# Per-slice signalling of the first modulated activation h_t between ScalarE, VectorE and TensorE

A Trainium2 kernel in raw Bass, reviewed for correctness before it was run.

## The reference

~~~python
import jax, jax.numpy as jnp
from jax import lax
import numpy as np
D_MODEL = 1024
BATCH = 1
SEQ = 128
DEPTH = 1
DEC_BATCH = 1
DEC_SEQ = 256
PAST_LEN = 128
GRID_W = 64
N_HEADS_A = 8
HEAD_DIM_A = 64
D_ATT = N_HEADS_A * HEAD_DIM_A
KH_MAX = 8
KW = 16
Q_BLOCK = 128
D_RNN = 512
N_RG_BLOCKS = 8
RG_BLOCK = D_RNN // N_RG_BLOCKS
CONV_W = 4
CONV_PAD = (2, 1)
RG_C = 8.0
N_EXPERTS = 64
TOP_K = 8
N_GROUPS = 8
TOPK_GROUP = 4
D_EXPERT = 256
D_SHARED = 256
ROUTED_SCALE = 2.5
N_MOD = 6
EPS = 1e-6
NEG = -1e30
D_IN = 3 * D_ATT + 2 * D_RNN + 2 * D_MODEL
SPLITS = (D_ATT, 2 * D_ATT, 3 * D_ATT, 3 * D_ATT + D_RNN, 3 * D_ATT + 2 * D_RNN, 3 * D_ATT + 2 * D_RNN + D_MODEL)
kernel_name = "hybrid_natten_rglru_moe_diffusion_step"
def rmsnorm(x, g):
    xf = x.astype(jnp.float32)
    y = xf * lax.rsqrt(jnp.mean(xf * xf, axis=-1, keepdims=True) + EPS)
    return (y * g.astype(jnp.float32)).astype(x.dtype)
def adaln(cvec, w, b):
    m = jax.nn.silu(cvec) @ w + b
    return m.reshape(cvec.shape[0], N_MOD, D_MODEL)
def modulate(h, m, i):
    return h * (1.0 + m[:, i + 1][:, None, :]) + m[:, i][:, None, :]
def dwconv(x, w, b):
    y = lax.conv_general_dilated(x, w[:, None, :], window_strides=(1,), padding=[CONV_PAD],
                                 dimension_numbers=('NWC', 'WIO', 'NWC'), feature_group_count=D_RNN)
    return y + b
def _lin_combine(e1, e2):
    a1, b1 = e1
    a2, b2 = e2
    return a1 * a2, a2 * b1 + b2
def rglru(xc, wa, ba, wx, bx, lam, h0, reverse):
    B, T, _ = xc.shape
    xb = xc.reshape(B, T, N_RG_BLOCKS, RG_BLOCK)
    r = jax.nn.sigmoid((jnp.einsum('btnd,nde->btne', xb, wa).reshape(B, T, D_RNN) + ba).astype(jnp.float32))
    i = jax.nn.sigmoid((jnp.einsum('btnd,nde->btne', xb, wx).reshape(B, T, D_RNN) + bx).astype(jnp.float32))
    log_a = -RG_C * r * jax.nn.softplus(-lam.astype(jnp.float32))
    a = jnp.exp(log_a)
    u = jnp.sqrt(jnp.maximum(1.0 - jnp.exp(2.0 * log_a), 0.0)) * (i * xc.astype(jnp.float32))
    if reverse:
        a, u = jnp.flip(a, 1), jnp.flip(u, 1)
    a_cum, u_cum = lax.associative_scan(_lin_combine, (a, u), axis=1)
    h = a_cum * h0.astype(jnp.float32)[:, None, :] + u_cum
    h_last = h[:, -1]
    if reverse:
        h = jnp.flip(h, 1)
    return h.astype(xc.dtype), h_last.astype(xc.dtype)
def rg_branch(xr, yg, conv_w, conv_b, rg_wa, rg_ba, rg_wx, rg_bx, rg_lam, h0_f, h0_b):
    xc = dwconv(xr, conv_w, conv_b)
    hf, hf_last = rglru(xc, rg_wa[0], rg_ba[0], rg_wx[0], rg_bx[0], rg_lam[0], h0_f, False)
    hb, hb_last = rglru(xc, rg_wa[1], rg_ba[1], rg_wx[1], rg_bx[1], rg_lam[1], h0_b, True)
    return (hf + hb) * jax.nn.gelu(yg), hf_last, hb_last
def merge(o_a, o_b, ga, gb, w_pa, w_pb, w_out):
    return (jax.nn.sigmoid(ga) * (o_a @ w_pa) + jax.nn.sigmoid(gb) * (o_b @ w_pb)) @ w_out
def ctx_attention(q, k, v):
    B, S, H, dh = q.shape
    nb = S // Q_BLOCK
    qb = q.reshape(B, nb, Q_BLOCK, H, dh).transpose(1, 0, 2, 3, 4)
    scale = HEAD_DIM_A ** -0.5
    def block(qi):
        s = jnp.einsum('bqhd,bshd->bhqs', qi, k).astype(jnp.float32) * scale
        p = jax.nn.softmax(s, axis=-1).astype(v.dtype)
        return jnp.einsum('bhqs,bshd->bqhd', p, v)
    o = lax.map(block, qb)
    return o.transpose(1, 0, 2, 3, 4).reshape(B, S, H * dh)
def na_attention(q, k, v, k_ctx, v_ctx, rpb):
    B, T, H, dh = q.shape
    rows = T // GRID_W
    kh = min(KH_MAX, rows)
    qg = q.reshape(B, rows, GRID_W, H, dh)
    kg = k.reshape(B, rows, GRID_W, H, dh)
    vg = v.reshape(B, rows, GRID_W, H, dh)
    r = jnp.arange(rows)
    row_idx = jnp.clip(r - kh // 2, 0, rows - kh)[:, None] + jnp.arange(kh)[None, :]
    k_rows = kg[:, row_idx]
    v_rows = vg[:, row_idx]
    w = jnp.arange(GRID_W)
    col_start = jnp.clip(w - KW // 2, 0, GRID_W - KW)
    col_in = (w[None, :] >= col_start[:, None]) & (w[None, :] < col_start[:, None] + KW)
    drow = row_idx - r[:, None] + (KH_MAX - 1)
    dcol = jnp.clip(w[None, :] - w[:, None], -(KW - 1), KW - 1) + (KW - 1)
    bias = rpb[:, drow[:, None, :, None], dcol[None, :, None, :]]
    scale = HEAD_DIM_A ** -0.5
    s_loc = jnp.einsum('brwhd,brjkhd->bhrwjk', qg, k_rows).astype(jnp.float32) * scale + bias[None].astype(jnp.float32)
    s_loc = jnp.where(col_in[:, None, :], s_loc, NEG)
    s_ctx = jnp.einsum('brwhd,bshd->bhrws', qg, k_ctx).astype(jnp.float32) * scale
    n_loc = kh * GRID_W
    s = jnp.concatenate([s_loc.reshape(B, H, rows, GRID_W, n_loc), s_ctx], axis=-1)
    p = jax.nn.softmax(s, axis=-1).astype(v.dtype)
    p_loc = p[..., :n_loc].reshape(B, H, rows, GRID_W, kh, GRID_W)
    p_ctx = p[..., n_loc:]
    o = jnp.einsum('bhrwjk,brjkhd->brwhd', p_loc, v_rows) + jnp.einsum('bhrws,bshd->brwhd', p_ctx, v_ctx)
    return o.reshape(B, T, H * dh)
def mixer_context(h, w_in, conv_w, conv_b, rg_wa, rg_ba, rg_wx, rg_bx, rg_lam, w_pa, w_pb, w_out):
    B, S, _ = h.shape
    q, k, v, xr, yg, ga, gb = jnp.split(h @ w_in, SPLITS, axis=-1)
    q = q.reshape(B, S, N_HEADS_A, HEAD_DIM_A)
    k = k.reshape(B, S, N_HEADS_A, HEAD_DIM_A)
    v = v.reshape(B, S, N_HEADS_A, HEAD_DIM_A)
    o_a = ctx_attention(q, k, v)
    h0 = jnp.zeros((B, D_RNN), h.dtype)
    o_b, hf, hb = rg_branch(xr, yg, conv_w, conv_b, rg_wa, rg_ba, rg_wx, rg_bx, rg_lam, h0, h0)
    return merge(o_a, o_b, ga, gb, w_pa, w_pb, w_out), k, v, hf, hb
def mixer_latent(h, k_ctx, v_ctx, h0_f, h0_b, rpb, w_in, conv_w, conv_b, rg_wa, rg_ba, rg_wx, rg_bx, rg_lam, w_pa, w_pb, w_out):
    B, T, _ = h.shape
    q, k, v, xr, yg, ga, gb = jnp.split(h @ w_in, SPLITS, axis=-1)
    q = q.reshape(B, T, N_HEADS_A, HEAD_DIM_A)
    k = k.reshape(B, T, N_HEADS_A, HEAD_DIM_A)
    v = v.reshape(B, T, N_HEADS_A, HEAD_DIM_A)
    o_a = na_attention(q, k, v, k_ctx, v_ctx, rpb)
    o_b, _, _ = rg_branch(xr, yg, conv_w, conv_b, rg_wa, rg_ba, rg_wx, rg_bx, rg_lam, h0_f, h0_b)
    return merge(o_a, o_b, ga, gb, w_pa, w_pb, w_out)
def moe(h, w_router, b_router, w_gate_e, w_up_e, w_down_e, w_gate_s, w_up_s, w_down_s):
    B, T, D = h.shape
    t = h.reshape(B * T, D)
    n = t.shape[0]
    s = jax.nn.sigmoid((t @ w_router).astype(jnp.float32))
    sb = s + b_router.astype(jnp.float32)
    grp = sb.reshape(n, N_GROUPS, N_EXPERTS // N_GROUPS)
    gscore = lax.top_k(grp, 2)[0].sum(-1)
    _, gidx = lax.top_k(gscore, TOPK_GROUP)
    gmask = jax.nn.one_hot(gidx, N_GROUPS, dtype=jnp.float32).sum(1) > 0
    emask = jnp.repeat(gmask, N_EXPERTS // N_GROUPS, axis=1)
    _, idx = lax.top_k(jnp.where(emask, sb, NEG), TOP_K)
    wk = jnp.take_along_axis(s, idx, axis=-1)
    wk = wk / jnp.sum(wk, axis=-1, keepdims=True) * ROUTED_SCALE
    gates = jnp.einsum('nk,nke->ne', wk, jax.nn.one_hot(idx, N_EXPERTS, dtype=jnp.float32)).astype(t.dtype)
    act = jax.nn.silu(jnp.einsum('nd,edf->nef', t, w_gate_e)) * jnp.einsum('nd,edf->nef', t, w_up_e) * gates[:, :, None]
    routed = jnp.einsum('nef,efd->nd', act, w_down_e)
    shared = (jax.nn.silu(t @ w_gate_s) * (t @ w_up_s)) @ w_down_s
    return (routed + shared).reshape(B, T, D)
def setup_inputs(seed: int = 0) -> dict:
    key = jax.random.key(seed)
    ks = jax.random.split(key, 40)
    def nrm(k, shape, scale):
        return jax.random.normal(k, shape, jnp.float32) * scale
    u = jax.random.uniform(ks[20], (DEPTH, 2, D_RNN), jnp.float32, minval=0.9, maxval=0.999)
    a0 = u ** (1.0 / RG_C)
    rg_lam = jnp.log(a0) - jnp.log1p(-a0)
    return {
        "x_prompt": nrm(ks[0], (BATCH, SEQ, D_MODEL), 1.0),
        "x_sample": nrm(ks[1], (DEC_BATCH, DEC_SEQ, D_MODEL), 1.0),
        "cache_k": nrm(ks[2], (DEC_BATCH, DEPTH, PAST_LEN, N_HEADS_A, HEAD_DIM_A), 1.0),
        "cache_v": nrm(ks[3], (DEC_BATCH, DEPTH, PAST_LEN, N_HEADS_A, HEAD_DIM_A), 1.0),
        "state_h_fwd": nrm(ks[4], (DEC_BATCH, DEPTH, D_RNN), 0.5),
        "state_h_bwd": nrm(ks[5], (DEC_BATCH, DEPTH, D_RNN), 0.5),
        "c": nrm(ks[6], (DEC_BATCH, D_MODEL), 1.0),
        "c_ctx": nrm(ks[7], (D_MODEL,), 1.0),
        "norm1_g": 1.0 + nrm(ks[8], (DEPTH, D_MODEL), 0.05),
        "norm2_g": 1.0 + nrm(ks[9], (DEPTH, D_MODEL), 0.05),
        "final_g": 1.0 + nrm(ks[10], (D_MODEL,), 0.05),
        "w_ada": nrm(ks[11], (DEPTH, D_MODEL, N_MOD * D_MODEL), 0.5 * D_MODEL ** -0.5),
        "b_ada": nrm(ks[12], (DEPTH, N_MOD * D_MODEL), 0.02),
        "w_in": nrm(ks[13], (DEPTH, D_MODEL, D_IN), D_MODEL ** -0.5),
        "rpb": nrm(ks[14], (DEPTH, N_HEADS_A, 2 * KH_MAX - 1, 2 * KW - 1), 0.5),
        "conv_w": nrm(ks[15], (DEPTH, CONV_W, D_RNN), CONV_W ** -0.5),
        "conv_b": nrm(ks[16], (DEPTH, D_RNN), 0.02),
        "rg_wa": nrm(ks[17], (DEPTH, 2, N_RG_BLOCKS, RG_BLOCK, RG_BLOCK), RG_BLOCK ** -0.5),
        "rg_ba": nrm(ks[18], (DEPTH, 2, D_RNN), 0.02),
        "rg_wx": nrm(ks[19], (DEPTH, 2, N_RG_BLOCKS, RG_BLOCK, RG_BLOCK), RG_BLOCK ** -0.5),
        "rg_bx": nrm(ks[21], (DEPTH, 2, D_RNN), 0.02),
        "rg_lam": rg_lam,
        "w_pa": nrm(ks[22], (DEPTH, D_ATT, D_MODEL), D_ATT ** -0.5),
        "w_pb": nrm(ks[23], (DEPTH, D_RNN, D_MODEL), D_RNN ** -0.5),
        "w_out": nrm(ks[24], (DEPTH, D_MODEL, D_MODEL), D_MODEL ** -0.5),
        "w_router": nrm(ks[25], (DEPTH, D_MODEL, N_EXPERTS), D_MODEL ** -0.5),
        "b_router": nrm(ks[26], (DEPTH, N_EXPERTS), 0.01),
        "w_gate_e": nrm(ks[27], (DEPTH, N_EXPERTS, D_MODEL, D_EXPERT), D_MODEL ** -0.5),
        "w_up_e": nrm(ks[28], (DEPTH, N_EXPERTS, D_MODEL, D_EXPERT), D_MODEL ** -0.5),
        "w_down_e": nrm(ks[29], (DEPTH, N_EXPERTS, D_EXPERT, D_MODEL), D_EXPERT ** -0.5),
        "w_gate_s": nrm(ks[30], (DEPTH, D_MODEL, D_SHARED), D_MODEL ** -0.5),
        "w_up_s": nrm(ks[31], (DEPTH, D_MODEL, D_SHARED), D_MODEL ** -0.5),
        "w_down_s": nrm(ks[32], (DEPTH, D_SHARED, D_MODEL), D_SHARED ** -0.5),
    }
def reference(x_prompt, x_sample, cache_k, cache_v, state_h_fwd, state_h_bwd, c, c_ctx,
              norm1_g, norm2_g, final_g, w_ada, b_ada, w_in, rpb, conv_w, conv_b,
              rg_wa, rg_ba, rg_wx, rg_bx, rg_lam, w_pa, w_pb, w_out,
              w_router, b_router, w_gate_e, w_up_e, w_down_e, w_gate_s, w_up_s, w_down_s):
    x_ctx = x_prompt
    x_lat = x_sample
    new_k, new_v, new_hf, new_hb = [], [], [], []
    for l in range(DEPTH):
        mix_w = (w_in[l], conv_w[l], conv_b[l], rg_wa[l], rg_ba[l], rg_wx[l], rg_bx[l], rg_lam[l],
                 w_pa[l], w_pb[l], w_out[l])
        moe_w = (w_router[l], b_router[l], w_gate_e[l], w_up_e[l], w_down_e[l],
                 w_gate_s[l], w_up_s[l], w_down_s[l])
        m = adaln(c_ctx[None, :], w_ada[l], b_ada[l])
        h = modulate(rmsnorm(x_ctx, norm1_g[l]), m, 0)
        o, kc, vc, hf, hb = mixer_context(h, *mix_w)
        x_ctx = x_ctx + m[:, 2][:, None, :] * o
        h = modulate(rmsnorm(x_ctx, norm2_g[l]), m, 3)
        x_ctx = x_ctx + m[:, 5][:, None, :] * moe(h, *moe_w)
        new_k.append(kc)
        new_v.append(vc)
        new_hf.append(hf)
        new_hb.append(hb)
        m = adaln(c, w_ada[l], b_ada[l])
        h = modulate(rmsnorm(x_lat, norm1_g[l]), m, 0)
        o = mixer_latent(h, cache_k[:, l], cache_v[:, l], state_h_fwd[:, l], state_h_bwd[:, l], rpb[l], *mix_w)
        x_lat = x_lat + m[:, 2][:, None, :] * o
        h = modulate(rmsnorm(x_lat, norm2_g[l]), m, 3)
        x_lat = x_lat + m[:, 5][:, None, :] * moe(h, *moe_w)
    y_prompt = rmsnorm(x_ctx, final_g)
    y_sample = rmsnorm(x_lat, final_g)
    return (y_prompt, y_sample, jnp.stack(new_k, axis=1), jnp.stack(new_v, axis=1),
            jnp.stack(new_hf, axis=1), jnp.stack(new_hb, axis=1))
_drawn_inputs = setup_inputs
def setup_inputs(seed=0):
    import zlib
    import numpy as np
    out = dict(_drawn_inputs(seed))
    spreads = {}
    factors = {'rpb': 3.898, 'rg_ba': 7.392, 'rg_bx': 6.679, 'cache_k': 4.194, 'cache_v': 3.262}
    for name, (base, spread) in spreads.items():
        noise = np.random.default_rng([zlib.crc32(name.encode()), seed]).standard_normal(out[name].shape)
        drawn = base * np.exp(spread * noise) if base else spread * noise
        out[name] = __import__('jax').numpy.asarray(drawn.astype(out[name].dtype))
    for name, factor in factors.items():
        out[name] = (out[name] * factor).astype(out[name].dtype)
    return out
~~~

## The kernel before

This version passed the check below.

Parts that the change does not touch are left out, as marked.

~~~python
from contextlib import ExitStack
import concourse.bass as bass
from concourse import mybir
F32 = mybir.dt.float32
BF16 = mybir.dt.bfloat16
I32 = mybir.dt.int32
F32R = mybir.dt.float32r
ALU = mybir.AluOpType
ACT = mybir.ActivationFunctionType
AX = mybir.AxisListType.X
P = 128
D = 1024
KD = D // P
NCTX, NLAT = 128, 256
NTOK = NCTX + NLAT
TT = NTOK // P
H, DH = 8, 64
DATT = H * DH
GW = 64
KH, KW = 8, 16
DRNN = 512
CT = DRNN // P
NE, TOPK, NG = 64, 8, 8
GE = NE // NG
FE = 256
EPS = 1e-6
RG_C = 8.0
SCALED = 2.5
BIG = 1e30
CAP = P
HALF = P // 2
WIDE, NARROW = 96, 32
ORDER0, ORDER = "MMMLLLHLLL", "MLHMLLML"
NGRP, NGRP_LATER, BPG0, BPG = 4, 5, len(ORDER0), len(ORDER)
AHEAD = BPG0 - BPG
EPG0, EPG = 2 * BPG0 - ORDER0.count("H"), 2 * BPG - ORDER.count("H")
EXPERTS_AHEAD = EPG0 - EPG
FIRST_BLK = BPG0 + (NGRP - 1) * BPG
LATER_BLK = NGRP_LATER * BPG
MAXPASS = 4
RING = 5
UN = BPG
NK = 3
NBLK = FIRST_BLK + LATER_BLK * (MAXPASS - 1)
NSIDE, NLATE = 2 * FIRST_BLK, 2 * LATER_BLK
NSEQ = NSIDE + NLATE * (MAXPASS - 1)
SEQ_AHEAD = 2 * AHEAD
EXPERTS_LATER = NGRP_LATER * EPG
FIXED = 3
HEAVY, MIDDLE, LIGHT = FIXED, 7, 52
EMPTY = 1024
MARK = 4096.0
TABLES = 3 + 6
RC = 387
LAT0 = 131
NTAB = NBLK
NVEC = 52
LOWEST = -3.0e38
CH = 256
QW = 32
NQ = P // QW
MODS = (0, 1, 3, 4, 2, 5)
NMOD = len(MODS) // 2
NADA = KD * NMOD
NPAIR = H // 2
NSTEP = 3 * NPAIR
def hybrid_step(nc, x_prompt, x_sample, cache_k, cache_v, state_f, state_b, c, c_ctx,
# ... lines 68 to 72 left out
    with ctx:
        KB = 1024
        arena = ctx.enter_context(nc.sbuf_tensor("arena", [P, 207 * 256 + 200], F32))
# ... lines 76 to 78 left out
        def sem(name):
            return ctx.enter_context(nc.semaphore(name))
        bank = [ctx.enter_context(nc.psum_tensor(f"bank{i}", [P, 512], F32)) for i in range(8)]
# ... lines 82 to 100 left out
        g2_sb = little("g2_sb", [P, KD])
        mod_t = little("mod_t", [P, 6, KD, 2])
        scale1 = little("scale1", [P, KD, 2])
        scale2 = little("scale2", [P, KD, 2])
        sumsq = little("sumsq", [P, 3, TT])
# ... lines 106 to 130 left out
        EX = 44
        SLOTS, HIGHS = 4, 2
# ... lines 133 to 135 left out
        chunk_hi = [at(f"chunk_hi{i}", [P, 2048], EX + 32 + 8 * i, F32R) for i in range(HIGHS)]
        h_t = at("h_t", [P, KD, NTOK], EX + 129.25)
        h_lo = at("h_lo", [P, KD, NTOK], EX + 48, F32R)
        h_hi = at("h_hi", [P, KD, NTOK], 24, F32R)
# ... lines 140 to 249 left out
        rpb_dram = nc.dram_tensor("rpb_dram", (7 * H, GW * P), F32, kind="Internal").ap()
        gate_dram = nc.dram_tensor("gate_dram", (2, 2 * D), F32, kind="Internal").ap()
        h2_dram = nc.dram_tensor("h2_dram", (NTOK, D), F32, kind="Internal").ap()
# ... lines 253 to 269 left out
        VALUE_BANK = (2, 3, 1)
        through = {j: n + 1 for n, (j, m) in enumerate(project_of)}
        NPROJ, FIRST_G = len(project_of), through[5]
# ... lines 273 to 280 left out
        S = {n: sem(n) for n in """cond_loaded vec_loaded cache_loaded bias_loaded block_loaded
            late_loaded router_loaded rpb_loaded
            pool_step ident_made zero_filled consts mask_made tables_made
            squares_summed rstd_made norm_made xhat1 xt1 xhat2 xt2
            cond_silu chunk_high chunk_ready ada_mm ada_row m_spread mod_copied h_ctx h_made h_high h_ready scale1_ready vec_mm vec_copied soft_step
            decay_ready w_mm w_evac ckt_mm ckt_evac kn_mm kn_evac kv_stored rpb_stored row_biased gate_stored mix_loaded ffn_gate_loaded
            s_mm max_ready exp_done p_ready pt_mm pt_evac o_mm o_evac
# ... lines 288 to 338 left out
        SHARED_BANK = (2, 3, 5)
        SHARED_OUT = (6, 3, 5)
        FIRST_LOADS = [turns[True][u][0] for u in range(FIXED)]
        SLOT0 = [(0, 3, 1, 4, 2)[x % RING] for x in range(EPG0)]
        SLOT = [(0, 3, 1, 4, 2)[(EPG0 + x) % RING] for x in range(EPG)]
# ... lines 344 to 607 left out
                go(pool.memset(ap, of(HALF)))
                by_block = ap.rearrange("p (g u h) -> p g u h", u=BPG, h=2)
                pool.memset(by_block[:, :, 2, :], of(P))
                pool.memset(by_block[:, :, 0:BPG:3, 0], of(WIDE))
                return pool.memset(by_block[:, :, 0:BPG:3, 1], of(NARROW))
            caps(shift[:, :], float).then_inc(S["tables_made"], 1)
            for ap, of in ((first_cap, float), (inv_cap, lambda n: 1.0 / n)):
                caps(ap[:, 2 * BPG0:NSIDE], of)
                go(pool.memset(ap[:, 0:2 * BPG0], of(HALF)))
                by_block = ap[:, 0:2 * BPG0].rearrange("p (u h) -> p u h", h=2)
                pool.memset(by_block[:, 0:FIXED, 0], of(WIDE))
                pool.memset(by_block[:, 0:FIXED, 1], of(NARROW))
                pool.memset(by_block[:, 6, :], of(P))
            for pas in range(1, MAXPASS):
                ins = pool.memset(limits[:, pas - 1:pas], pas - 1 + 0.004)
            ins.then_inc(S["tables_made"], 1)
            go(pool.memset(row_tab[:, :, :, :], 0.0))
            for t in range(TT):
                pool.memset(row_tab[:, :, t, 0], float(P * t - EMPTY))
            count(row_tab[:, :, :, 1], [[0, NTAB], [0, TT]], 0, 1).then_inc(S["tables_made"], 1)
            pool.wait_ge(S["out_done"], 2 * TT)
            for at_x in xg:
                ins = pool.memset(at_x[:, :], 0.0)
            go(ins)
            pool.wait_ge(S["h2_stored"], 16 * TT)
            def gather(i, u, col):
                pool.wait_ge(S["idx_ready"], i + 1)
                pool.sem_inc(S["pool_turn"], 1)
                pool.indirect_dma_start(xg[u % 2][:, :], None, h2_dram[:, :],
                                        bass.IndirectOffsetOnAxis(ap=slot_tok[:, col:col + 1], axis=0),
                                        bounds_check=NTOK - 1, oob_is_err=False).then_inc(gathered[u % 2], 16)
            def block_turn(b, first, last=False):
                for u in range(BPG0 if first else BPG):
                    i = block_no(b, u, first)
                    if not last or u + 2 < BPG:
                        pool.wait_ge(S["xgt_mm"], i + 1)
                        gather(i + 2, u + 2, col_of(u + 2, first))
                    if first and u == 0:
                        pool.wait_ge(S["shd_mm"], 2 * TT)
                        count(tok_no[:, :], [[1, NTOK]], 0).then_inc(S["zero_filled"], 1)
            gather(0, 0, col_of(0, True))
            gather(1, 1, col_of(1, True))
            pool.wait_ge(S["passes_ready"], 1)
            passes = pool.value_load(more_i[0:1, 0:1], min_val=0, max_val=MAXPASS - 1) + 1
            block_turn(0, True)
            with pool.Fori(1, last_group(passes)) as b:
                block_turn(b, False)
            block_turn(last_group(passes), False, True)
        @block.scalar
        def _(act):
            act.dma_start(cond_raw[:, 0, :], c_ctx.rearrange("(p k) -> p k", k=KD)).then_inc(S["cond_loaded"], 16)
            act.dma_start(cond_raw[:, 1, :], c[0].rearrange("(p k) -> p k", k=KD)).then_inc(S["cond_loaded"], 16)
            act.dma_start(g1_sb[:, :], norm1_g[0].rearrange("(p k) -> p k", k=KD)).then_inc(S["cond_loaded"], 16)
            act.dma_start(g2_sb[:, :], norm2_g[0].rearrange("(p k) -> p k", k=KD)).then_inc(S["cond_loaded"], 16)
            act.dma_start(b_t[:, :, :], b_ada[0].rearrange("(i p k) -> p i k", i=6, k=KD)).then_inc(S["cond_loaded"], 16)
            def squares(n, junk, signal):
                for t in range(TT):
                    if n == 0:
                        act.wait_ge(rows_loaded[t], 16)
                    else:
                        act.wait_ge(S["out_done"], TT + t + 1)
                    act.activation(junk[:, t, :], x_sb[:, t, :], ACT.Square,
                                   accum_out=sumsq[:, n, t:t + 1]).then_inc(signal, 1)
            squares(0, xhat, S["squares_summed"])
            act.wait_ge(S["cond_loaded"], 80)
            act.wait_ge(S["zero_filled"], 1)
            act.activation(cond_t[:, :, 0:2].rearrange("p k c -> p c k"), cond_raw[:, :, :], ACT.Silu).then_inc(S["cond_silu"], 1)
            act.wait_ge(S["scale1_ready"], 1)
            act.wait_ge(S["xt1"], TT)
            for half in range(2):
                for k in range(4 * half, 4 * half + 4):
                    ins = act.activation(h_t[:, k, 0:P], bank[k // 4][:, (k % 4) * P:(k % 4 + 1) * P], ACT.Identity,
                                         scale=scale1[:, k, 0:1], bias=mod_t[:, 0, k, 0:1])
                ins.then_inc(S["h_ctx"], 1)
            for half in range(2):
                act.wait_ge(S["h_ctx"], half + 1)
                act.wait_ge(S["h_made"], half + 1)
                ks = slice(4 * half, 4 * half + 4)
                act.activation(h_hi[:, ks, :], h_t[:, ks, :], ACT.Copy).then_inc(S["h_high"], 1)
            split_high(act, number[("in", in_order[1])])
            split_high(act, number[("in", in_order[2])])
            act.wait_ge(S["soft_step"], 1)
            act.activation(abs_lam[:, :], abs_lam[:, :], ACT.Exp, scale=-1.0).then_inc(S["soft_step"], 1)
            act.wait_ge(S["soft_step"], 2)
            act.wait_ge(S["consts"], 3)
            act.activation(softplus[:, :], abs_lam[:, :], ACT.Ln, bias=one[:, 0:1]).then_inc(S["soft_step"], 1)
            def evacuate(n):
                act.wait_ge(S["w_mm"], n + 1)
                src = bank[2 + n % 2]
                j, m = project_of[n]
                if j == 4:
                    act.sem_inc(S["w_evac"], 1)
                    return
                if j < 2:
                    ins = act.activation(q_t[:, 2 * j + m, :], src[:, 0:NTOK], ACT.Copy, scale=DH ** -0.5)
                elif j < 4:
                    ins = act.activation(k_t[:, 2 * (j - 2) + m, :], src[:, 0:NTOK], ACT.Copy)
                elif j < 6:
                    ins = act.activation(v_sb[:, m, :], bank[VALUE_BANK[m]][:, :], ACT.Copy)
                elif j < 8:
                    t = 2 * (j - 6) + m
                    if t == 0:
                        act.wait_ge(S["zero_filled"], 6)
                    act.activation(xr_pad[:, t, 2:2 + NCTX], src[:, 0:NCTX], ACT.Copy)
                    ins = act.activation(xr_pad[:, t, LAT0 + 2:LAT0 + 2 + NLAT], src[:, NCTX:NTOK], ACT.Copy)
                elif j < 10:
                    ins = act.activation(yg[:, 2 * (j - 8) + m, :], src[:, 0:NTOK], ACT.Copy)
                elif j < 14:
                    ins = act.activation(ga[:, 2 * (j - 10) + m, :], src[:, 0:NTOK], ACT.Tanh, scale=0.5)
                else:
                    ins = act.activation(gb[:, 2 * (j - 14) + m, :], src[:, 0:NTOK], ACT.Tanh, scale=0.5)
                ins.then_inc(S["w_evac"], 1)
            def split_after(i):
                split_high(act, number[("in", in_order[i + 2])])
            def grow(n, dst, by):
                for t in range(CT * (n % 2), CT * (n % 2) + CT):
                    act.activation(dst[:, t // CT, t % CT, :], gate_r[:, t // CT, t % CT, :], ACT.Exp, scale=by[:, t:t + 1],
                                   bias=by[:, t:t + 1]).then_inc(S["e2_done" if dst is gate_e else "a_done"], 1)
            for n in range(4):
                evacuate(n)
            split_after(1)
            for n in range(4, 6):
                evacuate(n)
            split_after(2)
            act.wait_ge(S["decay_ready"], 1)
            for n in range(16):
                kind, d, t = n // 8, n // CT % 2, n % CT
                act.wait_ge(S["gates_mm"], n + 1)
                j = kind * 8 + d * CT + t
                act.activation((gate_r, gate_i)[kind][:, d, t, :], bank[(0, 1, 4, 5)[n % 4]][:, 0:RC], ACT.Tanh, scale=0.5,
                               bias=half_b[:, j:j + 1]).then_inc(S["gates_tanh"], 1)
            act.wait_ge(S["gates_tanh"], 16)
            evacuate(6)
            grow(0, gate_e, decay2)
            evacuate(7)
            split_after(3)
            grow(1, gate_e, decay2)
            evacuate(8)
            act.wait_ge(S["e2_done"], 8)
            grow(0, gate_r, decay)
            evacuate(9)
            split_after(4)
            grow(1, gate_r, decay)
            evacuate(10)
            evacuate(11)
            split_after(5)
            act.wait_ge(S["e2_capped"], 1)
            act.activation(gate_e[:, :, :, :], gate_e[:, :, :, :], ACT.Sqrt, scale=-0.25,
                           bias=quarter[:, 0:1]).then_inc(S["root_done"], 1)
            act.wait_ge(S["rpb_stored"], 16)
            evacuate(12)
# ... lines 759 to 785 left out
            for s in range(NSTEP + 1):
                if s < NSTEP:
                    q, t = unit(s)
                    for e in range(2):
# ... lines 790 to 792 left out
                        if t == 0:
                            ins = act.activation(e_sb[:, e, 0:NCTX], bank[e][:, 0:NCTX], ACT.Exp,
                                                 bias=neg_max[:, e:e + 1], accum_out=row_sum[:, e:e + 1])
                        else:
                            ins = act.activation(e_sb[:, e, :], s_sb[:, e, :], ACT.Exp,
                                                 bias=neg_max[:, e:e + 1], accum_out=row_sum[:, e:e + 1])
                        ins.then_inc(S["exp_done"], 1)
                if s:
# ... lines 801 to 841 left out
            for t in range(TT):
                act.wait_ge(S["out_done"], TT + t + 1)
                act.activation(xhat2[:, t, :], x_sb[:, t, :], ACT.Square, scale=D ** -0.5,
                               accum_out=sumsq[:, 1, t:t + 1]).then_inc(S["squares_summed"], 1)
            act.wait_ge(S["scale2_ready"], 1)
            for t in range(TT):
                cond = int(t > 0)
                act.wait_ge(S["xt2"], 2 * t + 2)
                for k in range(4, KD):
                    ins = act.activation(h2_t[:, k, t * P:(t + 1) * P], bank[4 + (2 * t + 1) % 4][:, (k % 4) * P:(k % 4 + 1) * P],
                                         ACT.Identity, scale=scale2[:, k, cond:cond + 1], bias=mod_t[:, 3, k, cond:cond + 1])
                ins.then_inc(S["h2_act"], 1)
            act.wait_ge(S["router_mm"], 1)
# ... lines 855 to 886 left out
            def rows_out(i, col, done, outs=(5, 6)):
                act.wait_ge(S["dn_half"], i + 1)
                act.wait_ge(S["idx_ready"], i + 1)
                for half in range(2):
                    if half:
                        act.wait_ge(S["dn_used"], done)
                    act.activation(y_hi[:, half * 512:half * 512 + 512], bank[outs[half]][:, :], ACT.Copy,
                                   scale=slot_gate[:, col:col + 1]).then_inc(S["y_ready" if half else "y_half"], 1)
            def block_turn(b, first, last=False):
                for u in range(BPG0 if first else BPG):
# ... lines 897 to 911 left out
            shared_silu(2)
            for n in range(2 * TT):
                shared_out(n)
            block_turn(0, True)
            with act.Fori(1, last_group(passes)) as b:
                block_turn(b, False)
            block_turn(last_group(passes), False, True)
            rows_out(block_no(last_group(passes), BPG - 1, False), col_of(BPG - 1, False), passes * EXPERTS_LATER - (EXPERTS_LATER - NE), (3, 7))
            for t in range(TT):
                act.wait_ge(S["x2_ready"], t + 1)
                act.activation(squared[t][:, :], x_sb[:, t, :], ACT.Square,
                               accum_out=sumsq[:, 2, t:t + 1]).then_inc(S["squares_summed"], 1)
                act.wait_ge(S["squares_summed"], 2 * TT + t + 1)
                act.activation(sumsq[:, 2, t:t + 1], sumsq[:, 2, t:t + 1], ACT.Sqrt, scale=1.0 / D,
                               bias=eps_sb[:, 0:1]).then_inc(S["norm_made"], 1)
            act.wait_ge(S["hl_stored"], 32)
        @block.tensor
        def _(pe):
            def arrived(kind, i):
                n = number[(kind, i)]
                pe.wait_ge(S["chunk_ready"], split_no[n] + 1)
                return chunk_hi[split_no[n] % HIGHS], chunk_lo[slot[n]]
            def three_products(out, left, right, start, stop):
                pe.matmul(out, left[1], right[0], start=start, stop=False)
                pe.matmul(out, left[0], right[1], start=False, stop=False)
                return pe.matmul(out, left[0], right[0], start=False, stop=stop)
            pe.wait_ge(S["ident_made"], 1)
            for t in range(TT):
                pe.wait_ge(S["xhat1"], t + 1)
                for k in range(KD):
                    dst = bank[k // 4][:, (k % 4) * P:(k % 4 + 1) * P] if t == 0 else \
                        bank[2 + k // 2][:, (k % 2) * 2 * P + (t - 1) * P:(k % 2) * 2 * P + t * P]
                    mm = pe.transpose(dst, xhat[:, t, k:D:KD], ident[:, :])
                mm.then_inc(S["xt1"], 1)
            def modulate(i):
                n, (m, k) = number[("ada", i)], divmod(i, KD)
                pe.wait_ge(chunk_loaded[slot[n]], arrival[n])
                if i == 0:
                    pe.wait_ge(S["cond_silu"], 1)
                elif i == KD:
                    pe.wait_ge(S["mod_copied"], 2)
                for q in range(NQ):
                    cols = chunk_raw[slot[n]][:, q // 2 * D:q // 2 * D + D]
                    if m < 2:
                        mm = pe.matmul(bank[6][q * QW:(q + 1) * QW, :].rearrange("p (k n) -> p k n", k=4), cond_t[:, k, :],
                                       cols.rearrange("p (n k) -> p k n", k=KD)[:, 4 * (q % 2):4 * (q % 2) + 4, :],
                                       start=(k == 0), stop=(k == KD - 1))
                    else:
                        mm = pe.matmul(bank[7][q * QW:(q + 1) * QW, :], cond_t[:, k, :],
                                       cols[:, 512 * (q % 2):512 * (q % 2) + 512], start=(k == 0), stop=(k == KD - 1))
                mm.then_inc(S["ada_mm"], 1)
            def turn_rows(m):
                pe.wait_ge(S["ada_row"], m + 1)
                for j in range(4):
                    mm = pe.transpose(bank[6][:, j * P:(j + 1) * P], m_row[m][:, j * P:(j + 1) * P], ident[:, :])
                mm.then_inc(S["m_spread"], 1)
            for i in range(KD):
                modulate(i)
            turn_rows(0)
            pe.wait_ge(S["vec_loaded"], 7 * 16)
            pe.transpose(bank[7][:, 0:NVEC], vec_rows[:, :], ident[0:NVEC, 0:NVEC]).then_inc(S["vec_mm"], 1)
            def project(n, ks=range(KD)):
                j, m = project_of[n]
                if n >= 2 and ks[0] == 0:
                    pe.wait_ge(S["w_evac"], n - 1)
                out = bank[2 + n % 2]
                if j == in_order[0]:
                    c = number[("in", j)]
                    if n == 0:
                        pe.wait_ge(chunk_loaded[slot[c]], arrival[c])
                    for k in ks:
                        if n == 0 and k % 4 == 0:
                            pe.wait_ge(S["h_ctx"], k // 4 + 1)
                            pe.wait_ge(S["h_made"], k // 4 + 1)
                        mm = pe.matmul(out[:, 0:NTOK], chunk_raw[slot[c]][:, k * CH + m * P:k * CH + (m + 1) * P], h_t[:, k, :],
                                       start=(k == 0), stop=(k == KD - 1))
                elif j in (4, 5):
                    w = arrived("in", j)
                    if j == 4:
                        pe.wait_ge(S["w_evac"], n)
                    for t in range(TT) if j == 4 else (m,):
                        if j == 4 and t == TT - 1:
                            pe.wait_ge(S["kn_evac"], 1)
                        for k4 in range(4):
                            k = 4 * (j - 4) + k4
                            mm = three_products(bank[VALUE_BANK[t]][:, :], [a[:, k, t * P:(t + 1) * P] for a in (h_hi, h_lo)],
                                                [a[:, k4 * DATT:(k4 + 1) * DATT] for a in w], k == 0, k == KD - 1)
                    k = KD - 1
                else:
                    w = arrived("in", j)
                    if n == 2:
                        pe.wait_ge(S["h_ready"], 2)
                    for k in ks:
                        mm = three_products(out[:, 0:NTOK], [a[:, k * CH + m * P:k * CH + (m + 1) * P] for a in w],
                                            [a[:, k, :] for a in (h_hi, h_lo)], k == 0, k == KD - 1)
                if k == KD - 1:
                    mm.then_inc(S["w_mm"], 1)
            def later(j):
                for i in (KD + 2 * j, KD + 2 * j + 1):
                    modulate(i)
            for n in range(6):
                project(n)
            later(0)
            pe.wait_ge(S["block_loaded"], 8 * 16)
            pe.wait_ge(S["conv_done"], 1)
            for n in range(16):
                kind, d, t = n // 8, n // CT % 2, n % CT
                if n >= 4:
                    pe.wait_ge(S["gates_tanh"], n - 3)
                pe.matmul(bank[(0, 1, 4, 5)[n % 4]][:, 0:RC], block_w[:, d, kind, t, :], xc[:, t, :],
                          start=True, stop=True).then_inc(S["gates_mm"], 1)
            project(6)
            project(7)
            later(1)
            project(8)
            project(9)
            later(2)
            project(10)
            project(11)
            later(3)
            project(12)
            turn_rows(1)
            project(13)
            later(4)
            project(14)
            project(15)
            later(5)
            pe.wait_ge(S["gates_tanh"], 16)
            pe.wait_ge(S["cache_loaded"], 32)
            for m in range(4):
                mm = pe.transpose(bank[0][:, m * P:(m + 1) * P], ck_raw[:, m * P:(m + 1) * P], ident[:, :])
            mm.then_inc(S["ckt_mm"], 1)
            pe.wait_ge(S["w_evac"], 16)
            for m in range(4):
                mm = pe.transpose(bank[1][:, m * P:(m + 1) * P], k_t[:, m, 0:NCTX], ident[:, :])
            mm.then_inc(S["kn_mm"], 1)
            project(16)
            later(6)
            for n in range(17, 20):
                project(n)
            later(7)
            pe.wait_ge(S["ada_row"], NMOD)
            def scores(s):
                q, t = unit(s)
                if s:
# ... lines 1057 to 1370 left out
                        turn_tokens(i + 1, u + 1, first)
                    if u:
                        down(u - 1, b, first)
                    elif not first:
                        down(BPG - 1, b - 1, False)
                    pe.wait_ge(S["act_ready"], i + 1)
                    for k in range(2):
                        mm = pe.transpose(bank[4][:, k * P:(k + 1) * P], act_sb[:, k:FE:2], ident[:, :])
                    mm.then_inc(S["at_mm"], 1)
                    if not last or u + 3 < BPG:
                        pe.wait_ge(S["idx_ready"], i + 3)
                        block_rows(i + 3, u + 3)
                    if first and u == 0:
                        pe.wait_ge(S["shd_evac"], 2 * TT)
                    if not (first and u == 0) and not (last and u == BPG - 1):
                        place(i - 1, u)
                if last:
                    place_ending(b)
            turn_tokens(0, 0, True)
            shared_gate_up(2, range(6, KD))
            pe.wait_ge(S["passes_ready"], 1)
            passes = pe.value_load(more_i[0:1, 0:1], min_val=0, max_val=MAXPASS - 1) + 1
            shared_turn_act(1)
            pe.wait_ge(S["num_step"], 6)
            block_rows(2, 2)
            pe.wait_ge(S["shared_dn_loaded"], 16)
            shared_down(0)
            shared_turn_act(2)
            shared_down(1)
            shared_down(2)
            block_turn(0, True)
            with pe.Fori(1, last_group(passes)) as b:
                block_turn(b, False)
            block_turn(last_group(passes), False, True)
        @block.vector
        def _(dve):
            go = link(dve, S["dve_step"])
            CW, CB, BA, BX, LAM, H0 = 0, 16, 20, 28, 36, 44
            def normalise(n, t, dst, signal):
                dve.tensor_scalar(dst[:, t, :], x_sb[:, t, :], rstd[:, n, t:t + 1], None, ALU.mult).then_inc(signal, 1)
            for t in range(TT):
                dve.wait_ge(S["rstd_made"], t + 1)
                normalise(0, t, xhat, S["xhat1"])
            def modulations(m):
                dve.wait_ge(S["m_spread"], m + 1)
                by_half = bank[6][:, :].rearrange("p (j a h c) -> p a h j c", j=4, a=2, h=2)
                for a in range(2):
                    i = MODS[2 * m + a]
                    dve.tensor_tensor(mod_t[:, i, :, :].rearrange("p (h j) c -> p h j c", h=2), by_half[:, a, :, :, 0:2],
                                      b_t[:, i, :].rearrange("p (h j) -> p h j", h=2).unsqueeze(3).to_broadcast([P, 2, 4, 2]),
                                      ALU.add).then_inc(S["mod_copied"], 1)
            def later_row():
                dve.wait_ge(S["ada_mm"], 2 * KD)
                dve.tensor_copy(m_row[1][:, :], bank[6][:, :]).then_inc(S["ada_row"], 1)
            def gates_in_rows():
                dve.wait_ge(S["ada_mm"], NADA)
                dve.wait_ge(S["row_biased"], 64)
                go(dve.tensor_tensor(gate_rows[:, :], bank[7][:, :], bias_rows[:, :], ALU.add))
                dve.tensor_scalar(gate_rows[0:HALF, :], gate_rows[0:HALF, :], 0.5, None, ALU.mult).then_inc(S["ada_row"], 1)
            def scales(dst, i, g):
                go(dve.scalar_tensor_tensor(dst[:, :, :], mod_t[:, i, :, :], 1.0,
                                            g[:, :].unsqueeze(2).to_broadcast([P, KD, 2]), ALU.add, ALU.mult))
            dve.wait_ge(S["cond_loaded"], 80)
            dve.wait_ge(S["ada_mm"], KD)
            dve.tensor_copy(m_row[0][:, :], bank[6][:, :]).then_inc(S["ada_row"], 1)
            modulations(0)
            dve.wait_ge(S["mod_copied"], 2)
            scales(scale1, 1, g1_sb)
            dve.engine_nop().then_inc(S["scale1_ready"], 1)
            dve.wait_ge(S["xt1"], TT)
            for k in range(KD):
                ins = dve.tensor_scalar(h_t[:, k, P:NTOK], bank[2 + k // 2][:, (k % 2) * 2 * P:(k % 2 + 1) * 2 * P],
                                        scale1[:, k, 1:2], mod_t[:, 0, k, 1:2], ALU.mult, ALU.add)
                if k % 4 == 3:
                    ins.then_inc(S["h_made"], 1)
            for half in range(2):
                ks = slice(4 * half, 4 * half + 4)
                dve.wait_ge(S["h_high"], half + 1)
                dve.tensor_tensor(h_lo[:, ks, :], h_t[:, ks, :], h_hi[:, ks, :].bitcast(F32), ALU.subtract).then_inc(S["h_ready"], 1)
            dve.wait_ge(S["vec_mm"], 1)
            dve.tensor_copy(vec_t[:, :], bank[7][:, 0:NVEC]).then_inc(S["vec_copied"], 1)
            dve.wait_ge(S["vec_copied"], 1)
            go(dve.tensor_scalar(neg_lam[:, :], vec_t[:, LAM:LAM + 8], -1.0, None, ALU.mult))
            dve.tensor_tensor(abs_lam[:, :], vec_t[:, LAM:LAM + 8], neg_lam[:, :], ALU.max).then_inc(S["soft_step"], 1)
            go(dve.tensor_scalar(half_b[:, :], vec_t[:, BA:BA + 16], 0.5, None, ALU.mult))
            def low(i):
                split_low(dve, number[("in", in_order[i])])
            def convolve(t):
                dve.wait_ge(S["w_evac"], t + 1)
                go(dve.tensor_scalar(xc[:, t, :], xr_pad[:, t, 0:RC], vec_t[:, CW + t:CW + t + 1],
                                     vec_t[:, CB + t:CB + t + 1], ALU.mult, ALU.add))
                for tap in range(1, 4):
                    j = CW + tap * CT + t
                    go(dve.scalar_tensor_tensor(xc[:, t, :], xr_pad[:, t, tap:tap + RC], vec_t[:, j:j + 1],
                                                xc[:, t, :], ALU.mult, ALU.add))
            low(1)
            low(2)
            dve.wait_ge(S["soft_step"], 3)
            go(dve.scalar_tensor_tensor(softplus[:, :], neg_lam[:, :], 0.0, softplus[:, :], ALU.max, ALU.add))
            go(dve.tensor_scalar(decay2[:, :], softplus[:, :], -RG_C, None, ALU.mult))
            dve.tensor_scalar(decay[:, :], softplus[:, :], -RG_C / 2, None, ALU.mult).then_inc(S["decay_ready"], 1)
            for t in range(CT):
                convolve(t)
            dve.engine_nop().then_inc(S["conv_done"], 1)
            low(3)
            low(4)
            dve.wait_ge(S["gates_tanh"], 16)
            for d in range(2):
                go(dve.scalar_tensor_tensor(gate_i[:, d, :, :], gate_i[:, d, :, :], 1.0, xc[:, :, :], ALU.add, ALU.mult))
            low(5)
            dve.wait_ge(S["e2_done"], 8)
            dve.tensor_scalar(gate_e[:, :, :, :], gate_e[:, :, :, :], 1.0, None, ALU.min).then_inc(S["e2_capped"], 1)
            low(6)
            later_row()
            low(7)
            dve.wait_ge(S["root_done"], 1)
            for d in range(2):
                go(dve.tensor_tensor(gate_e[:, d, :, :], gate_e[:, d, :, :], gate_i[:, d, :, :], ALU.mult))
            def scan(d):
                dve.wait_ge(S["a_done"], 8)
                for t in range(CT):
                    for lo, hi, init in ((0, NCTX, 0.0), (LAT0, RC, vec_t[:, H0 + CT * d + t:H0 + CT * d + t + 1])):
                        cut = slice(lo, hi) if d == 0 else slice(hi - 1, lo - 1 if lo else None, -1)
                        go(dve.tensor_tensor_scan(gate_i[:, d, t, cut], gate_r[:, d, t, cut], gate_e[:, d, t, cut],
                                                  init, ALU.mult, ALU.add))
            modulations(1)
            scan(0)
            low(8)
            scan(1)
            low(9)
            go(dve.tensor_copy(h_last[:, 0:CT], gate_i[:, 0, :, NCTX - 1]))
            dve.tensor_copy(h_last[:, CT:2 * CT], gate_i[:, 1, :, 0]).then_inc(S["hl_ready"], 1)
            dve.wait_ge(S["gelu_done"], 1)
            for lo, hi, at_tok in ((0, NCTX, 0), (LAT0, RC, NCTX)):
                dst = ob_t[:, :, at_tok:at_tok + hi - lo]
                go(dve.tensor_tensor(dst, gate_i[:, 0, :, lo:hi], gate_i[:, 1, :, lo:hi], ALU.add))
                go(dve.tensor_tensor(dst, dst, yg[:, :, at_tok:at_tok + hi - lo], ALU.mult))
            dve.engine_nop().then_inc(S["ob_ready"], 1)
            low(10)
            gates_in_rows()
            low(11)
            split_next = 12
            for s in range(NSTEP + 1):
                if s:
                    n = NCTX if s - 1 < NPAIR else 384
                    for e in range(2):
# ... lines 1517 to 1580 left out
            def scale_rows(t):
                cond = int(t > 0)
                dve.wait_ge(S["xt2"], 2 * t + 1)
                for k in range(4):
                    ins = dve.tensor_scalar(h2_t[:, k, t * P:(t + 1) * P], bank[4 + 2 * t % 4][:, k * P:(k + 1) * P],
                                            scale2[:, k, cond:cond + 1], mod_t[:, 3, k, cond:cond + 1], ALU.mult, ALU.add)
                ins.then_inc(S["h2_ready"], 1)
            def normalise2(t):
# ... lines 1589 to 1735 left out
            AGAIN = NSIDE // 2 - BPG0
            PAIRS = ((slice(AGAIN, AGAIN + BPG, 3), slice(0, FIXED)), (slice(AGAIN + 2, AGAIN + 3), slice(6, 7)),
# ... lines 1738 to 1859 left out
_INS = ['x_prompt', 'x_sample', 'cache_k', 'cache_v', 'state_h_fwd', 'state_h_bwd', 'c', 'c_ctx', 'norm1_g', 'norm2_g',
        'final_g', 'w_ada', 'b_ada', 'w_in', 'rpb', 'conv_w', 'conv_b', 'rg_wa', 'rg_ba', 'rg_wx', 'rg_bx', 'rg_lam',
        'w_pa', 'w_pb', 'w_out', 'w_router', 'b_router', 'w_gate_e', 'w_up_e', 'w_down_e', 'w_gate_s', 'w_up_s', 'w_down_s']
_OUTS = [(1, 128, 1024), (1, 256, 1024), (1, 1, 128, 8, 64), (1, 1, 128, 8, 64), (1, 1, 512), (1, 1, 512)]
def kernel(**inputs):
# ... lines 1865 to 1870 left out
    for name in _INS:
        a = _np.ascontiguousarray(inputs[name])
        arrays[f"in_{name}_dram"] = a
        args.append(nc.dram_tensor(f"in_{name}_dram", a.shape, _mybir.dt.from_np(a.dtype), kind="ExternalInput").ap())
    for i, shape in enumerate(_OUTS):
        args.append(nc.dram_tensor(f"out_{i}_dram", shape, _mybir.dt.float32, kind="ExternalOutput").ap())
# ... lines 1877 to 1880 left out
~~~

## The change

The modulated, normalised input `h_t` is built in eight slices of the model dimension: ScalarE makes the context columns and VectorE the latent columns. Until now each engine signalled once per four slices, so the first projection on TensorE waited for half of `h_t` before its first matmul. The change signals `h_ctx` and `h_made` once per slice and lets the first projection wait slice by slice, so its accumulation starts as soon as slice 0 exists. The high-part copies on ScalarE keep their half-by-half granularity, with their wait values rescaled to 4 and 8.

~~~diff
--- before.py
+++ after.py
@@ -675,14 +675,13 @@
             act.wait_ge(S["scale1_ready"], 1)
             act.wait_ge(S["xt1"], TT)
             for half in range(2):
                 for k in range(4 * half, 4 * half + 4):
-                    ins = act.activation(h_t[:, k, 0:P], bank[k // 4][:, (k % 4) * P:(k % 4 + 1) * P], ACT.Identity,
-                                         scale=scale1[:, k, 0:1], bias=mod_t[:, 0, k, 0:1])
-                ins.then_inc(S["h_ctx"], 1)
+                    act.activation(h_t[:, k, 0:P], bank[k // 4][:, (k % 4) * P:(k % 4 + 1) * P], ACT.Identity,
+                                   scale=scale1[:, k, 0:1], bias=mod_t[:, 0, k, 0:1]).then_inc(S["h_ctx"], 1)
             for half in range(2):
-                act.wait_ge(S["h_ctx"], half + 1)
-                act.wait_ge(S["h_made"], half + 1)
+                act.wait_ge(S["h_ctx"], 4 * half + 4)
+                act.wait_ge(S["h_made"], 4 * half + 4)
                 ks = slice(4 * half, 4 * half + 4)
                 act.activation(h_hi[:, ks, :], h_t[:, ks, :], ACT.Copy).then_inc(S["h_high"], 1)
             split_high(act, number[("in", in_order[1])])
             split_high(act, number[("in", in_order[2])])
@@ -979,11 +978,11 @@
                     c = number[("in", j)]
                     if n == 0:
                         pe.wait_ge(chunk_loaded[slot[c]], arrival[c])
                     for k in ks:
-                        if n == 0 and k % 4 == 0:
-                            pe.wait_ge(S["h_ctx"], k // 4 + 1)
-                            pe.wait_ge(S["h_made"], k // 4 + 1)
+                        if n == 0:
+                            pe.wait_ge(S["h_ctx"], k + 1)
+                            pe.wait_ge(S["h_made"], k + 1)
                         mm = pe.matmul(out[:, 0:NTOK], chunk_raw[slot[c]][:, k * CH + m * P:k * CH + (m + 1) * P], h_t[:, k, :],
                                        start=(k == 0), stop=(k == KD - 1))
                 elif j in (4, 5):
                     w = arrived("in", j)
@@ -1438,12 +1437,10 @@
             scales(scale1, 1, g1_sb)
             dve.engine_nop().then_inc(S["scale1_ready"], 1)
             dve.wait_ge(S["xt1"], TT)
             for k in range(KD):
-                ins = dve.tensor_scalar(h_t[:, k, P:NTOK], bank[2 + k // 2][:, (k % 2) * 2 * P:(k % 2 + 1) * 2 * P],
-                                        scale1[:, k, 1:2], mod_t[:, 0, k, 1:2], ALU.mult, ALU.add)
-                if k % 4 == 3:
-                    ins.then_inc(S["h_made"], 1)
+                dve.tensor_scalar(h_t[:, k, P:NTOK], bank[2 + k // 2][:, (k % 2) * 2 * P:(k % 2 + 1) * 2 * P],
+                                  scale1[:, k, 1:2], mod_t[:, 0, k, 1:2], ALU.mult, ALU.add).then_inc(S["h_made"], 1)
             for half in range(2):
                 ks = slice(4 * half, 4 * half + 4)
                 dve.wait_ge(S["h_high"], half + 1)
                 dve.tensor_tensor(h_lo[:, ks, :], h_t[:, ks, :], h_hi[:, ks, :].bitcast(F32), ALU.subtract).then_inc(S["h_ready"], 1)
~~~

## The check

The check is the build for the chip, then a run in the instruction-level simulator with its race detector on. The run must end, and the outputs must be finite and agree with the reference within bounds. The ways it can end:

A. it passes
B. a data race: two accesses to the same memory (SBUF, PSUM or DRAM) that nothing orders, a PSUM bank conflict among them
C. a semaphore race: a wait that different increments can meet, or an increment or clear that is not ordered with a wait and can change what the wait sees
D. deadlock or hang: instructions wait on each other for ever, whether the build finds the cycle, the simulator stops, or the run times out
E. NaN or inf turns up in an output or on the way
F. wrong values: finite, but they differ from the reference by more than the check allows
G. a read of memory that was never written or still holds another tile's data, or an access out of bounds
H. the build refuses the kernel: no space, an operand or instruction that the hardware rules do not allow, or a check of the builder such as low-precision accumulation
I. the chip stops the program with an error

## The review, before the run

**PSUM bank 2: the doubtful place.** The latent transposes go to `bank[2 + k // 2][:, (k % 2) * 2 * P + (t - 1) * P:...]`. Slices 0 and 1 therefore share bank 2, with slice 0 in columns 0-255 and slice 1 in columns 256-511. Slices 2 and 3 share bank 3, 4 and 5 share bank 4, and 6 and 7 share bank 5. VectorE reads them in the order of k through `bank[2 + k // 2][:, (k % 2) * 2 * P:(k % 2 + 1) * 2 * P]`.

TensorE's first projection uses `out = bank[2 + n % 2]`, which for n = 0 is bank 2. It writes `out[:, 0:NTOK]`, columns 0-383, and its first matmul has `start=True`. Bank 2 is thus both the source of slices 0 and 1 and the destination of projection 0.

Before the change, that matmul waited for `h_made >= 1`, signalled after `k % 4 == 3`. Slices 0 to 3 had then been read, so banks 2 and 3 were free. The wait guarded the new data and also the reuse of the bank.

After the change, k = 0 waits for `h_made >= 1`, which now means only that slice 0 is finished. VectorE's next instruction reads bank 2, columns 256-511, for slice 1. The matmul writes columns 0-383, so columns 256-383 overlap on all 128 partitions. They hold slice 1 of the first 128 latent tokens.

No other wait closes this:
- `h_ctx` counts ScalarE, which reads banks 0 and 1 only.
- `chunk_loaded` counts a DMA.
- The `w_evac` wait in `project` applies only from n = 2.
- `turn_rows(0)` and the `vec_mm` transpose precede all of this and wait for nothing later on VectorE.

The wait for `h_made >= 2` stands before the k = 1 matmul, which is too late for the k = 0 write.

The overlap is also likely in time. VectorE goes straight on to a 256-column PSUM read while TensorE is released. Even with disjoint columns, the Trainium skill's PSUM page says a TensorE write and a VectorE access to one bank and quadrant collide. Ordering alone suffices for a race report; if nothing reported it, slice 1 could be modulated from projection sums.

**Banks 3 to 5.** Projection 1 writes bank 3 after projection 0 in program order, hence after `h_made >= 8`. Later users of banks 4 and 5 come after that too. Safe.

**h_t in SBUF.** Matmul k reads `h_t[:, k, :]` after `h_ctx >= k + 1` and `h_made >= k + 1`. Both writers of that slice have finished. Safe.

**Counts.** Each semaphore now receives 8 increments, each from one engine in order. TensorE waits for 1 to 8. ScalarE waits for `4 * half + 4`, that is 4 and 8. No wait exceeds its total, so no deadlock appears in the shown code. A left-out waiter with an old value would be satisfied early, not blocked.

**h_hi and h_lo.** ScalarE's copy still follows both writers of its half. VectorE's subtraction still waits for `h_high >= half + 1`, which is incremented twice as before. `h_ready >= 2` still guards n = 2. Unchanged.

**Shapes, dtypes, numerics.** The operands, accumulation flags and matmul order are the same. The instructions differ only in their semaphore waits and updates, so nothing new should be refused by the build. No uninitialised read is added.

**Least trust:** `pe.wait_ge(S["h_made"], k + 1)` at n = 0, k = 0, ahead of a write into a bank from which slice 1 has still to be read.

Chances: A 4%, B 91%, C 1%, D 1%, E 0.5%, F 1.5%, G 0.5%, H 0.3%, I 0.2%.

Forecast: B.

## The result

The version failed with a data race.

~~~text
PsumBankConflict: PSUM bank conflict (core 0): PE WRITE(bank2) and the earlier DVE READ(bank2) both use PSUM bank 2, partitions 0-31, and nothing orders them: the earlier instruction is DVE instruction #10 and engine PE is only synchronized with DVE instructions through #9. Two engines may not access one 2048-byte PSUM bank within the same 32-partition quadrant at the same time, reads included and whether or not their bytes overlap (here partitions 0-127 on DVE and 0-127 on PE): the bank is one single-ported RAM per partition and the hardware does not arbitrate. On trn2 the NEFF runs to completion and NRT reports TRAINIUM_NC_ERROR_TYPE_PSUM_COLLISION (NRT_EXEC_COMPLETED_WITH_ERR, code 1004), a colliding read can return corrupted data and a colliding Activation or DVE write is mostly dropped; measured for every pairing of a PE write, an Activation read or write and a DVE read or write in one block, clean across quadrants and across banks. Order the two with a semaphore wait, or put them on different banks. (neuron-cc's scheduler fences such pairs, in a pass concourse does not run; Tile serializes the accesses to each PSUM bank.)
Prior Instruction I-7052 : DVE TensorScalarPtr out=[dt.float32@h_t_100_set+512:[[3072, 128], [1, 256]]] in=[dt.float32@bank2_set+256:[[512, 128], [1, 256]], dt.float32@scale1_60_set+3:[[16, 128], [1, 1]], dt.float32@mod_t_59_set+3:[[96, 128], [1, 1]]] op0=AluOpType.mult reverse0=False op1=AluOpType.add reverse1=False apply_transpose=False is_tensor_scalar_addr=False is_scalar_tensor_tensor=False is_tensor_tensor_scan=False negate_second_output=False  update:S[h_made]++1
Current Instruction I-2569 :  PE Matmult wait:S[h_made]>=1 out=[dt.float32@bank2_set:[[512, 128], [1, 384]]] in=[dt.float32@h_t_100_set:[[3072, 128], [1, 384]], dt.float32@chunk_raw2_90_set:[[2048, 128], [1, 128]]] start_tensor_calc=True stop_tensor_calc=False tile_size=(128, 128) tile_position=(0, 0) 
~~~

## The repair

A later version passed the same check. Against the failing version:

~~~diff
--- before.py
+++ after.py
@@ -975,19 +975,19 @@
                     pe.wait_ge(S["w_evac"], n - 1)
                 out = bank[2 + n % 2]
                 if j == in_order[0]:
                     c = number[("in", j)]
                     if n == 0:
                         pe.wait_ge(chunk_loaded[slot[c]], arrival[c])
                     for k in ks:
                         if n == 0:
                             pe.wait_ge(S["h_ctx"], k + 1)
-                            pe.wait_ge(S["h_made"], k + 1)
+                            pe.wait_ge(S["h_made"], max(k + 1, 2))
                         mm = pe.matmul(out[:, 0:NTOK], chunk_raw[slot[c]][:, k * CH + m * P:k * CH + (m + 1) * P], h_t[:, k, :],
                                        start=(k == 0), stop=(k == KD - 1))
                 elif j in (4, 5):
                     w = arrived("in", j)
                     if j == 4:
                         pe.wait_ge(S["w_evac"], n)
                     for t in range(TT) if j == 4 else (m,):
                         if j == 4 and t == TT - 1:
                             pe.wait_ge(S["kn_evac"], 1)
~~~

## Why

**The fault.** Bank 2 has two roles at this point. It holds the transposed latent columns of slices 0 and 1, which VectorE reads through `bank[2 + k // 2][:, (k % 2) * 2 * P:(k % 2 + 1) * 2 * P]`. It is also the output of the first projection, `out = bank[2 + n % 2]` with n = 0.

Before the change, VectorE signalled `h_made` only under `if k % 4 == 3`. The value 1 therefore meant that slices 0 to 3 had been read out of banks 2 and 3. TensorE's wait for 1 ahead of its k = 0 matmul proved that the latent columns were ready and also that bank 2 was free.

The change moved the increment onto every `tensor_scalar` and made the wait `pe.wait_ge(S["h_made"], k + 1)`. At k = 0 that is still a wait for 1, but 1 now means slice 0 alone. The wait matches the latent columns the matmul reads. It no longer covers the bank the matmul writes, because slice 1 is still to be read from that bank.

**How the message comes about.** The earlier instruction writes `h_t_100_set+512` and reads `bank2_set+256`. A row of `h_t` is 8 × 384 = 3072 elements, so slice 1 starts at 384 and its latent part at 384 + 128 = 512. The offset `+3` in `scale1` is k = 1, condition 1. This is VectorE's k = 1 read.

The current instruction is a matmul with `wait:S[h_made]>=1` and `start_tensor_calc=True`, writing 384 columns from the start of bank 2. That is k = 0 of projection 0.

The tool says that PE is synchronized with DVE through #9 while the read is #10. The shown VectorE code agrees if the count starts at 1 and leaves out waits, and the left-out helpers add no counted instruction: three normalisations, one row copy, two modulations, one scale and one `engine_nop` make eight, so slice 0 is #9 and slice 1 is #10.

The columns overlap as well. The matmul writes 0-383 and the read takes 256-511, so 256-383 are shared. The message notes that the conflict stands whether or not the bytes overlap.

**The repair.** One line changes: `pe.wait_ge(S["h_made"], max(k + 1, 2))`. At k = 0 TensorE now waits for 2, which means both readers of bank 2 have completed. At k = 1 the value is 2 either way, and for k = 2 to 7 it stays k + 1. No line of the repair is unrelated.

This is a cure. It restores a real order between the last VectorE read of bank 2 and the first write into it. No matching line is needed for bank 3: projection 1 writes it after projection 0 in TensorE's order, hence after the wait for 8. `h_ctx` needs no change, because ScalarE reads banks 0 and 1 there.

The first matmul now waits for two slices from VectorE and one from ScalarE, instead of four from each before the change.

**Not settled.** The run stopped at this conflict, so it says nothing of later code; the later version passing does. No timing is shown, so the gain from the finer signals is unknown. Nothing shown gives wrong values from this race.

## On a chip

Yes, it could do harm on a chip. The Trainium skill's PSUM page says the hardware does not arbitrate between a TensorE write and a VectorE read of one bank and quadrant: the run completes with error 1004 and the read can return wrong data. From the code, a slightly later read without a collision could still take projection sums for slice 1 in columns 256-383; whether the two would meet in time on a chip was not run.

## The review in hindsight

The review was right in both the letter and the place. The deciding step was to ask what the old wait had protected besides the data: "The wait guarded the new data and also the reuse of the bank."

It then put numbers on the new value. `h_made >= 1` leaves slice 1's read of columns 256-511 open against a write of columns 0-383. It also went through the other waits before k = 0 and found that none closed the gap. The tool named the same pair of instructions.

One sentence goes further than the evidence: "The overlap is also likely in time." The code shows that VectorE goes straight on to the read, but no timing was shown, and the argument did not need it, as the review itself said that ordering alone suffices for a race report.

## What to carry to other kernels

When a semaphore is made finer, list everything the old coarse value proved, including that a buffer was free for reuse, and check that each consumer's new value still proves every part that this consumer relies on. For a matmul, check the wait against the PSUM bank it writes as well as the operands it reads: every earlier read or write of that bank by another engine, in the quadrants the matmul writes, must be ordered by a wait before the first write. Count by whole bank and quadrant, since two engines on disjoint columns of one bank and quadrant still conflict.
